# A change to a kernel

A Trainium2 kernel in raw Bass. Each change is traced through the code before it is run; then its result is given, and at the end why.

## The inputs

From the reference program:

~~~python
D_MODEL = 1024
BATCH = 1
SEQ = 2048
DEPTH = 1
DEC_BATCH = 8
DEC_SEQ = 8
PAST_LEN = 4096
PAGE_SIZE = 128
N_HEADS = 8
HEAD_DIM = 64
N_KV_HEADS = 2
ATTN_WIDTH = N_HEADS * HEAD_DIM
KV_WIDTH = N_KV_HEADS * HEAD_DIM
IDX_HEADS = 8
IDX_DIM = 64
IDX_ROPE_DIM = 32
TOPK_MAX = 256
CONV_CH = D_MODEL - ATTN_WIDTH
CONV_W = 31
D_FF = 2816
FFN_CONV_W = 3
PLE_DIM = 256
ROPE_THETA = 10000.0
EPS = 1e-6
Q_BLOCK = 128
NEG = -1e30
IN_Q = ATTN_WIDTH
IN_K = IN_Q + KV_WIDTH
IN_V = IN_K + KV_WIDTH
IN_QI = IN_V + IDX_HEADS * IDX_DIM
IN_KI = IN_QI + IDX_DIM
IN_WI = IN_KI + IDX_HEADS
D_IN = IN_WI + 2 * CONV_CH
kernel_name = 'hymba_dsa_conformer_convffn_step'
~~~

The reference program's inputs, by name, type and shape:

~~~text
x_prompt: float32 [1, 2048, 1024]
x_sample: float32 [8, 8, 1024]
p_prompt: float32 [1, 1, 2048, 256]
p_sample: float32 [1, 8, 8, 256]
cache_k: float32 [1, 320, 128, 2, 64]
cache_v: float32 [1, 320, 128, 2, 64]
cache_idx_k: float32 [1, 320, 128, 64]
state_conv: float32 [1, 8, 30, 512]
state_ffn_conv: float32 [1, 8, 2, 5632]
page_table: int32 [8, 32]
g_mix: float32 [1, 1024]
w_in: float32 [1, 1024, 2376]
g_idx_k: float32 [1, 64]
b_idx_k: float32 [1, 64]
w_dw: float32 [1, 31, 512]
b_dw: float32 [1, 512]
g_conv_ln: float32 [1, 512]
b_conv_ln: float32 [1, 512]
w_out: float32 [1, 1024, 1024]
g_ffn: float32 [1, 1024]
w_up: float32 [1, 1024, 5632]
w_ffn_conv: float32 [1, 3, 5632]
b_ffn_conv: float32 [1, 5632]
w_down: float32 [1, 2816, 1024]
g_ple: float32 [1, 1024]
w_ple_gate: float32 [1, 1024, 1024]
w_ple: float32 [1, 256, 1024]
g_final: float32 [1024]
~~~

## The kernel

This version passes the check below. Parts that the changes do not touch are left out, as marked.

~~~python
from contextlib import ExitStack
import numpy as np
import concourse.bass as bass
from concourse import mybir
F32 = mybir.dt.float32
BF16 = mybir.dt.bfloat16
I32 = mybir.dt.int32
ALU = mybir.AluOpType
ACT = mybir.ActivationFunctionType
AX_X = mybir.AxisListType.X
P = 128
D = 1024
KT_D = D // P
SEQ = 2048
DEC_B = 8
DEC_T = 8
NS = DEC_B * DEC_T
# ... lines 18 to 20 left out
HEADS = 8
# ... lines 22 to 27 left out
TILE = 512
N_TILES = SEQ // TILE
ALL = SEQ + NS
TOPK = 256
# ... lines 32 to 42 left out
ES = PAST + NS
class Counts:
    def __init__(self, eng):
        self.eng, self.n, self.loops = eng, {}, []
    def now(self, sem, off=0):
        v = self.n.get(sem.name, 0) + off
        for i, per in self.loops:
            if sem.name in per:
                v = i * per[sem.name] + v
        return v
    def next(self, sem, k=1):
        self.n[sem.name] = self.n.get(sem.name, 0) + k
        return self.now(sem)
class Turns:
    def __init__(self, counts, turns, per):
        self.c, self.turns, self.per = counts, turns, {s.name: k for s, k in per.items()}
    def __enter__(self):
        self.ctx = self.c.eng.Fori(0, self.turns)
        i = self.ctx.__enter__()
        self.start = dict(self.c.n)
        self.c.loops.append((i, self.per))
        return i
    def __exit__(self, kind, exc, tb):
        self.c.loops.pop()
        if kind is None:
            for s in set(self.c.n) | set(self.per):
                grown = self.c.n.get(s, 0) - self.start.get(s, 0)
                assert grown == self.per.get(s, 0), (s, grown, self.per.get(s, 0))
                self.c.n[s] = self.start.get(s, 0) + grown * self.turns
        return self.ctx.__exit__(kind, exc, tb)
def build(nc, a, out):
    ctx = ExitStack()
    with ctx:
        def sb(name, shape, dt=F32):
            return ctx.enter_context(nc.sbuf_tensor(name, shape, dt))
        def sem(name):
            return ctx.enter_context(nc.semaphore(name))
        H = sb("residual", [P, KT_D, TILE])
        RING = sb("weight_ring", [P, 2, 2048])
# ... lines 82 to 90 left out
        PLEIN = sb("ple_in", [P, 2, TILE])
        CAR = sb("ffn_carry", [P, 2 * FT, 2])
        CARS = sb("ffn_carry_sample", [P, 2 * FT, DEC_B * 2])
        WI = sb("idx_head_w", [P, SEQ // P, HEADS])
        WIS = sb("idx_head_w_sample", [P, HEADS // 2])
        MM = sb("const_mats", [P, 6, P])
        NDIAG = sb("neg_diag", [P, P], BF16)
        SELB = sb("neg_select", [NS, 4, P], BF16)
        CM = sb("causal", [P, 4, TILE], BF16)
        CMS = sb("causal_sample", [NS, NS], BF16)
        WV = sb("w_v_wi", [P, KT_D, P + HEADS])
        WPLE = sb("w_ple", [P, 2, D])
# ... lines 103 to 109 left out
        TINY = sb("tiny", [P, 4])
        NMAX = sb("neg_max", [P, HEADS])
        RSUM = sb("row_sum", [P, HEADS])
        RINV = sb("row_inv", [P, HEADS])
# ... lines 114 to 117 left out
        def view(at, shape, dt=F32):
            n = int(np.prod(shape))
# ... lines 120 to 122 left out
            if len(shape) == 2:
                v = v.rearrange("p (x y) -> p x y", x=shape[0])
            if len(shape) == 3:
                v = v.rearrange("p (x y z) -> p x y z", x=shape[0], y=shape[1])
# ... lines 127 to 129 left out
        KT = view(8192, [SEQ])
        KIT = view(10240, [SEQ])
        V = view(12288, [SEQ // P, P])
        Q = view(U0, [4, TILE])
        QI = view(U0 + 2048, [4, TILE])
        QS = view(U0 + 4096, [2, 4, P])
        SC = view(U0 + 5120, [SEQ])
        R = view(U0 + 7168, [2, TILE])
        NF = view(U0 + 8192, [SEQ], BF16)
        PR = view(U0 + 9216, [2, SEQ])
        PT = view(U0 + 13312, [2, TILE])
# ... lines 141 to 144 left out
        XCs = view(0, [KT_D, NS])
        XNs = view(512, [KT_D, NS])
        Qs = view(1024, [4, NS])
        QIs = view(1280, [4, NS])
        KTs = view(1536, [NS])
        KITs = view(1600, [NS])
        Vs = view(1664, [1, P])
        L0 = 1792
        KIS = view(L0, [4, PAST])
# ... lines 154 to 157 left out
        SCs = view(S0, [ES])
        SAs = SCs
        QZ = view(S0 + ES, [4, 4, P])
        NFs = view(S0 + ES, [ES], BF16)
        QF = view(S0 + ES + 2080, [4, P])
        QB = view(S0 + ES + 2592, [DEC_B, 64])
        Rs = view(S0 + ES + 3104, [2, TILE])
        PTs = view(S0 + ES + 4128, [2, TILE])
        AFs = view(U0, [FT, NS])
        UBs = view(U0 + FT * TILE, [2 * DEC_B * (DEC_T + 2)])
        TCs = view(U0 + FT * TILE + 1028, [2, NS])
        SLs = view(U0 + FT * TILE + 2052, [NS])
        PS = ctx.enter_context(nc.psum_tensor("ps", [P, 8, 512], F32))
        PP = [PS[:, b, :] for b in range(4)]
        AUX = PS[:, 4, :]
        NRM = PS[:, 5, :]
        TOK = PS[:, 6, :]
        S4 = PS[:, 4:8, :].rearrange("p b n -> p (b n)")
# ... lines 176 to 190 left out
        rope_done = sem("rope_done")
        sig_full = sem("glu_sigmoid_ready")
        glu_done = sem("glu_ready")
        conv_step = sem("conv_step")
        cc_full = sem("conv_centred")
        cn_full = sem("conv_scaled")
        cs_full = sem("conv_output_ready")
        tok_full = sem("token_major_ready")
        tok_used = sem("token_major_copied")
        pair_free = sem("pair_banks_free")
        up_in = sem("up_rows_ready")
        up_conv = sem("up_convolved")
        up_silu = sem("up_silu_ready")
        up_act = sem("up_product_ready")
        gate_sig = sem("gate_sigmoid_ready")
        ple_full = sem("ple_in_psum")
        gate_done = sem("gate_added")
        y_full = sem("y_ready")
        y_out = sem("y_stored")
# ... lines 210 to 216 stand in the diff
        nf_full = sem("selection_ready")
        m_full = sem("row_max_ready")
        s_exp = sem("exp_ready")
        sum_full = sem("row_inverse_ready")
        p_full = sem("probs_scaled")
        tr_full = sem("transposes_ready")
        pt_full = sem("probs_t_ready")
        pt_used = sem("probs_t_used")
        o_used = sem("attention_out_copied")
        pt_load = sem("page_table_loaded")
        ki_full = sem("idx_pages_loaded")
        k_full = sem("k_pages_loaded")
        v_full = sem("v_pages_loaded")
        zero_full = sem("spread_zeroed")
        qz_full = sem("sample_queries_spread")
        sc_full = sem("sample_scores_ready")
        hi_full = sem("upper_half_ready")
        dve_step = sem("dve_step")
        act_step = sem("act_step")
# ... lines 236 to 240 left out
        class Tile:
            def __init__(self, g):
                self.g = g
                self.sample = s = g == N_TILES
                self.n = NS if s else TILE
# ... lines 246 to 248 left out
                self.cols = slice(self.c0, self.c0 + self.n)
                self.m = NS if s else P
                self.blocks = self.n // self.m
                self.nch = g + 1
                self.e = self.nch * TILE
                self.xn = XNs if s else XN
                self.xc = XCs if s else XC
                self.q = Qs if s else Q
                self.qi = QIs if s else QI
                self.kt = KTs if s else KT[:, self.cols]
# ... lines 259 to 272 left out
        mat = {n: MM[:, k, :] for k, n in enumerate(("ones", "swap64", "swap32", "mean64", "mean512", "ident"))}
        @block.sync
        def _(sp):
# ... lines 276 to 278 left out
            def fetch(src, width, uses):
                s = item[0] % 2
                if n.loops or item[0] >= 2:
                    sp.wait_ge(mm_done, n.now(mm_done))
# ... lines 283 to 285 left out
            def stream(src, first, count, width, uses, before):
# ... lines 287 to 296 left out
                with Turns(n, count // 2, {mm_done: 2 * uses}) as i:
# ... lines 298 to 302 left out
            def pages(dst, src, i, first, done):
                page = sp.value_load(PTAB[0:1, bass.ds(i + first, 1)], min_val=0, max_val=src.shape[0] - 1)
                sp.dma_start(dst[:, bass.ds(i * PAGE, PAGE)], src[page, :, :]).then_inc(done, 16)
            for t in tiles:
# ... lines 307 to 314 left out
                if t.sample:
                    for bp in range(4):
                        if bp == 0:
                            sp.wait_ge(nf_full, BLOCKS + 1)
                        else:
                            sp.wait_ge(o_used, BLOCKS + bp)
                        with sp.Fori(0, 2 * N_PAGES) as i:
                            page = sp.value_load(PTAB[0:1, bass.ds(i + bp * 2 * N_PAGES, 1)], min_val=0,
                                                 max_val=a["k_t"].shape[0] - 1)
                            for dst, src, done in ((KB, a["k_t"], k_full), (VB, a["v_pages"], v_full)):
                                sp.dma_start(dst.rearrange("p s k -> p (s k)")[:, bass.ds(i * PAGE, PAGE)],
# ... lines 326 to 330 left out
        def _(pl):
            n = Counts(pl)
            for dst, name in ((MM, "mats"), (NDIAG, "ndiag"), (SELB, "selb"), (CM, "cm"), (CMS, "cms"),
# ... lines 334 to 337 left out
            pl.memset(TINY[:, :], 0.0)
# ... lines 339 to 341 left out
            for t in tiles:
# ... lines 343 to 350 left out
                pl.wait_ge(rope_done, 10 * g + 2)
# ... lines 352 to 354 left out
                pl.wait_ge(tok_used, 4 * g + t.blocks)
                if t.sample:
                    pl.dma_start(out["v"][cols, :], Vs[0:NS, 0, :]).then_inc(io_out, 16)
                else:
                    pl.dma_start(out["v"][cols, :].rearrange("(b p) n -> p b n", p=P),
                                 V[:, 4 * g:4 * g + 4, :]).then_inc(io_out, 16)
# ... lines 361 to 380 left out
                pl.sem_inc(tile_done, 1)
        @block.tensor
        def _(pe):
            n = Counts(pe)
            item, sqs, aux, toks, su = [0], [0], [0], [0], [0]
            mm = nc.tensor.matmul
            AUXB = [PS[:, 4, :], PS[:, 7, :]]
            def sum_squares(t, matrix, count):
                for k in range(count):
                    pe.wait_ge(sq_full, n.next(sq_full))
                    mm(NRM[:, 0:t.n], mat[matrix], SQ[:, sqs[0] % 2, 0:t.n], start=k == 0, stop=k == count - 1)\
# ... lines 392 to 398 left out
            def pair(t, banks, src):
                s = weights()
                w = RING[:, s, :].rearrange("p (m k n) -> p m k n", m=2, k=KT_D)
                for m in range(2):
                    for k in range(KT_D):
                        ins = mm(banks[m][:, 0:t.n], w[:, m, k, :], src[:, k, 0:t.n], start=k == 0,
                                 stop=k == KT_D - 1)
                    ins.then_inc(mm_done, 1)
            def to_aux(t, ready, matrix, src):
                pe.wait_ge(ready, n.next(ready))
                pe.wait_ge(aux_free, n.next(aux_free))
                mm(AUXB[aux[0] % 2][:, 0:t.n], mat[matrix], src, start=True, stop=True).then_inc(aux_full, 1)
                aux[0] += 1
            def in_proj(t):
                pe.wait_ge(xn_full, n.next(xn_full))
                banks = [PP[0:2], PP[2:4]]
# ... lines 415 to 431 left out
                            to_aux(t, raw_full, "swap32", RAW[:, m, 0:t.n])
                for b in range(t.blocks):
                    if toks[0]:
                        pe.wait_ge(tok_used, toks[0])
                    for k in range(KT_D):
                        ins = mm(TOK[0:t.m, 0:P + HEADS], t.xn[:, k, b * P:b * P + t.m], WV[:, k, :],
                                 start=k == 0, stop=k == KT_D - 1)
                    ins.then_inc(tok_full, 1)
                    toks[0] += 1
                pe.wait_ge(conv_step, 4 * CONV_W * (t.g + 1))
                pe.wait_ge(aux_free, n.next(aux_free))
                for j in range(4):
                    ins = mm(AUXB[aux[0] % 2][:, 0:t.n], mat["mean512"], t.xc[:, 4 + j, 0:t.n], start=j == 0,
                             stop=j == 3)
                ins.then_inc(aux_full, 1)
                aux[0] += 1
                sum_squares(t, "mean512", 4)
            def attention(t):
# ... lines 450 to 462 stand in the diff
                            u = h * nch + c
                            if u >= 4:
                                pe.wait_ge(s_read, n.now(s_read, u - 3))
# ... lines 466 to 512 stand in the diff
                pe.wait_ge(qz_full, 1)
                pe.wait_ge(ki_full, 16 * DEC_B * N_PAGES)
                base = n.now(s_read)
                def bank(u):
                    if u >= 4:
                        pe.wait_ge(s_read, base + u - 3)
                    return PS[:, 4 + u % 4, :]
                u = 0
                for hp in range(4):
                    for c in range(8):
                        S = bank(u)
                        for s in range(4):
                            ins = mm(S, QZ[:, hp, s, :], KIS[:, s, c * TILE:(c + 1) * TILE], start=s == 0,
                                     stop=s == 3)
                        ins.then_inc(s_full, 1)
                        u += 1
                    mm(bank(u)[:, 0:NS], QF[0:64, hp, :], KITs[0:64, :], start=True, stop=True).then_inc(s_full, 1)
                    u += 1
                pe.wait_ge(nf_full, BLOCKS + 1)
                for bp in range(4):
                    pe.wait_ge(k_full, 32 * N_PAGES * (bp + 1))
                    for c in range(9):
                        w = TILE if c < 8 else NS
                        S = bank(u)
                        u += 1
                        for b in range(2):
                            keys = KB[:, b, c * TILE:(c + 1) * TILE] if c < 8 else KTs[:, 0:NS]
                            mm(S[64 * b:64 * b + 64, 0:w], QB[:, 2 * bp + b, :], keys, start=True, stop=False,
                               skip_group_check=True)
                        mm(S[:, 0:w], SELB[:, bp, :], NFs[0:NS, c * TILE:c * TILE + w], start=False, stop=True,
                           skip_group_check=True).then_inc(s_full, 1)
                    pe.wait_ge(p_full, n.next(p_full))
                    pe.wait_ge(v_full, 32 * N_PAGES * (bp + 1))
                    if bp:
                        pe.wait_ge(o_used, BLOCKS + bp)
                    for c in range(9):
                        k4, w = (4, P) if c < 8 else (1, NS)
                        pe.wait_ge(pt_full, n.next(pt_full))
                        for k in range(k4):
                            at = c * TILE + k * P
                            ins = nc.tensor.transpose(PP[c % 2][0:w, k * P:(k + 1) * P], SAs[:, at:at + w],
                                                      mat["ident"])
                        ins.then_inc(tr_full, 1)
                        pe.wait_ge(pt_full, n.now(pt_full, 2))
                        for b in range(2):
                            for k in range(k4):
                                lhs = VB[:, b, (4 * c + k) * P:(4 * c + k + 1) * P] if c < 8 else Vs[0:NS, 0, :]
                                ins = mm(PP[2 + b][:, 0:64], lhs,
                                         PTs[0:w, c % 2, k * P + 64 * b:k * P + 64 * b + 64],
                                         start=c == 0 and k == 0, stop=c == 8)
                        ins.then_inc(pt_used, 1)
                pe.wait_ge(o_used, BLOCKS + 4)
            def pairs(t, src, count):
                pe.wait_ge(pair_free, n.now(pair_free, 2))
                base = item[0]
                with Turns(n, count // 2, {pair_free: 2, w_full[0]: 16, w_full[1]: 16}):
                    for p in range(2):
                        pe.wait_ge(pair_free, n.next(pair_free))
                        pair(t, PP[2 * p:2 * p + 2], src)
                item[0] = base + count
            def down(t):
                pe.wait_ge(pair_free, n.now(pair_free, 2))
                pe.wait_ge(up_act, 1 + UP_PAIRS * (t.g + 1))
                base = item[0]
                with Turns(n, KT_D // 2, {pair_free: 2, w_full[0]: 32, w_full[1]: 32}):
                    for m in range(2):
                        pe.wait_ge(pair_free, n.next(pair_free))
                        for half in range(2):
                            s = weights()
                            for k in range(HALF_FT):
                                ins = mm(PP[m][:, 0:t.n], RING[:, s, k * P:(k + 1) * P],
                                         t.af[:, half * HALF_FT + k, 0:t.n], start=half == 0 and k == 0,
                                         stop=half == 1 and k == HALF_FT - 1)
                            ins.then_inc(mm_done, 1)
                item[0] = base + DOWN_HALVES
            def gate(t):
                pe.wait_ge(pair_free, n.now(pair_free, 2))
                pe.wait_ge(xn_full, n.next(xn_full))
                for j in range(GATE_PAIRS):
                    if j:
                        pe.wait_ge(gate_done, 8 * t.g + 2 * j)
                    pair(t, PP[0:2], t.xn)
                    for m in range(2):
                        for k in range(2):
                            at = (2 * j + m) * P
                            ins = mm(PP[2 + m][:, 0:t.n], WPLE[:, k, at:at + P], PLEIN[:, k, 0:t.n], start=k == 0,
                                     stop=k == 1)
                    ins.then_inc(ple_full, 1)
            pe.wait_ge(c_full, 16 * 12)
            n.next(pt_full, 0)
# ... lines 603 to 619 left out
        def _(ac):
            n = Counts(ac)
            sqs, aux, toks = [0], [0], [0]
            A = nc.scalar
            AUXB = [PS[:, 4, :], PS[:, 7, :]]
            ac.sem_inc(pair_free, 2)
            ac.sem_inc(up_act, 1)
            ac.sem_inc(pt_full, 2)
            ac.sem_inc(sq_free, 2)
            def step(ins):
                ins.then_inc(act_step, 1)
                ac.wait_ge(act_step, n.next(act_step))
            def squares(t, src, count, ready=None):
                for k in range(count):
# ... lines 634 to 636 left out
                    A.activation(SQ[:, sqs[0] % 2, 0:t.n], src[:, k, 0:t.n], ACT.Square).then_inc(sq_full, 1)
                    sqs[0] += 1
            def std(t, src, scale):
                A.activation(RS[:, 0:t.n], src[:, 0:t.n], ACT.Sqrt, bias=EPSC[:, 0:1], scale=scale)\
                    .then_inc(rs_full, 1)
            def norm(t):
                squares(t, H, KT_D)
                ac.wait_ge(sq_free, n.now(sq_free, 2))
                std(t, NRM, 1.0 / D)
            def in_proj(t):
                g, w = t.g, t.n
                for m in range(2):
                    ac.wait_ge(mm_done, t.mm0 + 1 + m)
                    A.copy(RAW[:, m, 0:w], PP[m][:, 0:w]).then_inc(raw_full, 1)
                ac.wait_ge(cen_full, g + 1)
                A.activation(T3[:, 0:w], RAW[:, 1, 0:w], ACT.Square).then_inc(var_in, 1)
                ac.wait_ge(aux_full, 13 * g + 3)
                std(t, AUXB[(13 * g + 2) % 2], 1.0)
                for p in range(1, 5):
                    for m in range(2):
                        ac.wait_ge(mm_done, t.mm0 + 2 * p + m + 1)
                        ac.wait_ge(rope_done, 10 * g + 2 * p + m - 1)
                        A.mul(RAW[:, m, 0:w], PP[2 * (p % 2) + m][:, 0:w], 0.125 if p <= 2 else 1.0)\
                            .then_inc(raw_full, 1)
                for j in range(4):
                    ac.wait_ge(mm_done, t.mm0 + 10 + 2 * j + 2)
                    if j < 2:
                        ac.wait_ge(rope_done, 10 * g + 9 + j)
                    else:
                        ac.wait_ge(glu_done, 4 * g + j - 1)
                    A.activation(SG[:, j % 2, 0:w], PP[2 * ((j + 1) % 2) + 1][:, 0:w], ACT.Sigmoid)\
                        .then_inc(sig_full, 1)
                for b in range(t.blocks):
                    toks[0] += 1
                    ac.wait_ge(tok_full, toks[0])
                    at = 0 if t.sample else 4 * g + b
                    A.mul(WI[0:t.m, at, :], TOK[0:t.m, P:P + HEADS], WI_SCALE)
                    A.copy(Vs[0:NS, 0, :] if t.sample else V[:, at, :], TOK[0:t.m, 0:P]).then_inc(tok_used, 1)
                squares(t, t.xc[:, 4:8, :], 4, cc_full)
                ac.wait_ge(sq_free, n.now(sq_free, 2))
                std(t, NRM, 1.0)
                for j in range(4):
                    ac.wait_ge(cn_full, n.next(cn_full))
                    A.activation(t.xc[:, 4 + j, 0:w], t.xc[:, 4 + j, 0:w], ACT.Silu, bias=DWB[:, 2, j:j + 1],
                                 scale=DWB[:, 1, j:j + 1]).then_inc(cs_full, 1)
# ... lines 682 to 714 stand in the diff
                for s in range(4):
                    for half in range(2):
                        b = s + 4 * half
                        for h in range(2):
                            A.copy(QZ[64 * half:64 * half + 64, :, s, 64 * h + 8 * b:64 * h + 8 * b + 8],
                                   QIs[64 * h:64 * h + 64, :, 8 * b:8 * b + 8])
                for h in range(2):
                    A.copy(QF[0:64, :, 64 * h:64 * h + 64], QIs[64 * h:64 * h + 64, :, :])
                    A.copy(WIS[64 * h:64 * h + 64, :], WI[0:64, 0, h:HEADS:2])
                for kv in range(2):
                    for j in range(4):
                        at = 32 * kv + 8 * j
                        last = A.copy(QB[64 * kv:64 * kv + 64, :, at:at + 8],
                                      Qs[64 * kv:64 * kv + 64, j, :].rearrange("p (b t) -> p b t", b=DEC_B))
                last.then_inc(qz_full, 1)
                for u in range(36):
                    w = NS if u % 9 == 8 else TILE
                    ac.wait_ge(s_full, n.next(s_full))
                    ac.wait_ge(r_used, n.next(r_used))
                    A.activation(Rs[:, u % 2, 0:w], PS[:, 4 + u % 4, 0:w], ACT.Relu).then_inc(s_read, 1)
                ac.wait_ge(sc_full, 1)
                A.copy(HI[0:NS, :], SCs[NS:P, :]).then_inc(hi_full, 1)
                for bp in range(4):
                    for c in range(9):
                        w = TILE if c < 8 else NS
                        ac.wait_ge(s_full, n.next(s_full))
                        A.copy(SAs[:, c * TILE:c * TILE + w], PS[:, 4 + (36 + 9 * bp + c) % 4, 0:w])\
                            .then_inc(s_read, 1)
                    ac.wait_ge(m_full, n.next(m_full))
                    A.activation(SAs, SAs, ACT.Exp, bias=NMAX[:, 0:1], scale=1.0, accum_out=RSUM[:, 0:1])\
                        .then_inc(s_exp, 1)
                    for c in range(9):
                        w, k = (P, TILE) if c < 8 else (NS, P)
                        ac.wait_ge(tr_full, n.next(tr_full))
                        ac.wait_ge(pt_used, n.next(pt_used))
                        A.copy(PTs[0:w, c % 2, 0:k], PP[c % 2][0:w, 0:k]).then_inc(pt_full, 1)
                    ac.wait_ge(pt_used, n.now(pt_used, 2))
                    for b in range(2):
                        for kv in range(2):
                            r = slice(64 * kv, 64 * kv + 64)
                            at = 8 * (2 * bp + b)
                            last = A.copy(XCs[r, 0:4, at:at + 8],
                                          PP[2 + b][r, 32 * kv:32 * kv + 32].rearrange("p (j q) -> p j q", j=4))
# ... lines 758 to 763 stand in the diff
                        for m in range(2):
                            f = i * 4 + (2 * p + m)
                            ac.wait_ge(mm_done, f + (t.mm0 + MM_P + MM_O + 1))
                            src = t.seqs(PP[2 * p + m][:, 0:t.n])
                            state = car[:, bass.ds(f, 1), :].rearrange("p o (b t) -> p (o b) t", b=t.b)
                            A.copy(t.ub(m)[:, :, 0:2], state).then_inc(act_step, 1)
                            A.copy(t.ub(m)[:, :, 2:2 + t.t], src)
                            A.activation(t.tc[:, m, 0:t.n], PP[2 * p + m][:, 0:t.n], ACT.Identity,
                                         bias=FCW[:, bass.ds(f, 1), 3], scale=FCW[:, bass.ds(f, 1), 2])\
                                .then_inc(up_in, 1)
                            ac.wait_ge(act_step, n.next(act_step))
                            A.copy(TINY[:, 3:4], TINY[:, 2:3])
                            ins = A.copy(state, src[:, :, t.t - 2:t.t])
                            if m:
                                ins.then_inc(pair_free, 1)
                        ac.wait_ge(up_conv, n.next(up_conv))
                        A.activation(t.sl[:, 0:t.n], t.tc[:, 0, 0:t.n], ACT.Silu).then_inc(up_silu, 1)
            def gate(t):
                for k in range(KT_D):
# ... lines 783 to 785 left out
                    A.activation(SG[:, k % 2, 0:t.n], PP[k % 2][:, 0:t.n], ACT.Sigmoid).then_inc(gate_sig, 1)
# ... lines 787 to 808 left out
        def _(ve):
            n = Counts(ve)
            aux, ropes = [0], [0]
            W = nc.vector
            AUXB = [PS[:, 4, :], PS[:, 7, :]]
            ve.sem_inc(aux_free, 2)
            ve.sem_inc(r_used, 2)
            ve.sem_inc(pt_used, 2)
            def step(ins):
                ins.then_inc(dve_step, 1)
                ve.wait_ge(dve_step, n.next(dve_step))
            def rstd(t):
                ve.wait_ge(rs_full, n.next(rs_full))
                step(W.reciprocal(RS[:, 0:t.n], RS[:, 0:t.n]))
            def norm(t, which):
                rstd(t)
                for k in range(KT_D):
                    ins = W.scalar_tensor_tensor(out=t.xn[:, k, 0:t.n], in0=H[:, k, 0:t.n],
                                                 scalar=GAIN[:, which, k:k + 1], in1=RS[:, 0:t.n], op0=ALU.mult,
                                                 op1=ALU.mult)
                return ins
# ... lines 830 to 833 left out
            def rope(t, raw, table, dst):
                w = t.n
                if ropes[0]:
                    ve.wait_ge(rope_done, ropes[0])
                ropes[0] += 1
                W.tensor_tensor(T1[:, 0:w], raw, ROPE[:, table, 0:w], ALU.mult)
                S = next_aux()
                W.tensor_tensor(T2[:, 0:w], S[:, 0:w], ROPE[:, table + 1, 0:w], ALU.mult).then_inc(aux_free, 1)
                n.next(aux_free)
                ve.wait_ge(aux_free, n.now(aux_free, 2))
                W.tensor_tensor(dst, T1[:, 0:w], T2[:, 0:w], ALU.add).then_inc(rope_done, 1)
            def in_proj(t):
                g, w = t.g, t.n
                if t.sample or g:
                    if not t.sample:
                        W.tensor_copy(GLU.rearrange("p (j t) -> p j t", j=4)[:, :, 0:CONV_W - 1],
# ... lines 850 to 853 left out
                S = next_aux()
                W.tensor_tensor(RAW[:, 1, 0:w], RAW[:, 1, 0:w], S[:, 0:w], ALU.subtract).then_inc(cen_full, 1)
# ... lines 856 to 859 left out
                W.reciprocal(RS[:, 0:w], RS[:, 0:w]).then_inc(aux_free, 1)
                n.next(aux_free)
                ve.wait_ge(aux_free, n.now(aux_free, 2))
                W.tensor_tensor(RAW[:, 1, 0:w], RAW[:, 1, 0:w], RS[:, 0:w], ALU.mult).then_inc(aux_free, 1)
                n.next(aux_free)
                ve.wait_ge(aux_free, n.now(aux_free, 2))
                W.tensor_scalar(RAW[:, 1, 0:w], RAW[:, 1, 0:w], IDXLN[:, 0:1], IDXLN[:, 1:2], ALU.mult, ALU.add)\
# ... lines 867 to 874 left out
                for j in range(4):
                    ve.wait_ge(sig_full, n.next(sig_full))
                    ve.wait_ge(mm_done, t.mm0 + 10 + 2 * j + 1)
                    W.tensor_tensor(t.glu(j)[:, :, CONV_W - 1:], t.seqs(PP[2 * ((j + 1) % 2)][:, 0:w]),
                                    t.seqs(SG[:, j % 2, 0:w]), ALU.mult).then_inc(glu_done, 1)
                ve.wait_ge(glu_done, 4 * (g + 1))
                for j in range(4):
                    W.tensor_scalar(t.seqs(t.xc[:, 4 + j, 0:w]), t.glu(j)[:, :, 0:t.t], DWW[:, j, 0:1],
                                    DWB[:, 0, j:j + 1], ALU.mult, ALU.add).then_inc(conv_step, 1)
                n.next(conv_step, 4)
                with Turns(n, CONV_W - 1, {conv_step: 4}) as tap:
                    for j in range(4):
                        ve.wait_ge(conv_step, n.next(conv_step) + (-4))
                        W.scalar_tensor_tensor(out=t.seqs(t.xc[:, 4 + j, 0:w]), in0=t.glu(j)[:, :, bass.ds(tap + 1, t.t)],
                                               scalar=DWW[:, j, bass.ds(tap + 1, 1)],
                                               in1=t.seqs(t.xc[:, 4 + j, 0:w]), op0=ALU.mult, op1=ALU.add)\
                            .then_inc(conv_step, 1)
                ve.wait_ge(conv_step, n.now(conv_step))
                S = next_aux()
                for j in range(4):
                    W.tensor_tensor(t.xc[:, 4 + j, 0:w], t.xc[:, 4 + j, 0:w], S[:, 0:w], ALU.subtract)\
                        .then_inc(cc_full, 1)
                ve.wait_ge(rs_full, n.next(rs_full))
                W.reciprocal(RS[:, 0:w], RS[:, 0:w]).then_inc(aux_free, 1)
                n.next(aux_free)
                ve.wait_ge(aux_free, n.now(aux_free, 2))
                for j in range(4):
                    W.tensor_tensor(t.xc[:, 4 + j, 0:w], t.xc[:, 4 + j, 0:w], RS[:, 0:w], ALU.mult)\
                        .then_inc(cn_full, 1)
            def accumulate(first, S, relu, weight, lag):
                ve.wait_ge(s_read, n.next(s_read))
                n.next(r_used)
                if first:
                    W.tensor_scalar(S, relu, weight, None, ALU.mult).then_inc(r_used, 1)
# ... lines 909 to 928 stand in the diff
                                       op0=ALU.is_lt, op1=ALU.max).then_inc(nf_full, 1)
# ... lines 930 to 956 stand in the diff
                    c, hp = u % 9, u // 9
                    w = TILE if c < 8 else NS
                    accumulate(hp == 0, SCs[:, c * TILE:c * TILE + w], Rs[:, u % 2, 0:w], WIS[:, hp:hp + 1], 9)
                ve.wait_ge(r_used, n.now(r_used, 2))
# ... lines 961 to 967 stand in the diff
                    ve.wait_ge(s_exp, n.next(s_exp))
                    W.reciprocal(RINV[:, 0:1], RSUM[:, 0:1]).then_inc(sum_full, 1)
                    ve.wait_ge(sum_full, n.next(sum_full))
                    W.tensor_scalar(SAs, SAs, RINV[:, 0:1], None, ALU.mult).then_inc(p_full, 1)
            def add_to_residual(t, count, mm_off, uses, bank):
                with Turns(n, count // 2, {}) as i:
                    for p in range(2):
                        for m in range(2):
                            k = i * 4 + (2 * p + m)
                            ve.wait_ge(mm_done, k + (t.mm0 + mm_off + 1))
                            h = H[:, bass.ds(k, 1), 0:t.n].rearrange("p o n -> p (o n)")
                            ins = W.tensor_tensor(h, h, PP[2 * p + m][:, 0:t.n], ALU.add)
                        ins.then_inc(pair_free, 1)
            def add_down(t):
                with Turns(n, KT_D // 2, {}) as i:
                    for m in range(2):
                        k = i * 2 + m
                        ve.wait_ge(mm_done, i * 4 + (t.mm0 + MM_P + MM_O + MM_UP + 2 * m + 2))
                        h = H[:, bass.ds(k, 1), 0:t.n].rearrange("p o n -> p (o n)")
                        W.tensor_tensor(h, h, PP[m][:, 0:t.n], ALU.add).then_inc(pair_free, 1)
            def up(t):
                w = t.n
                with Turns(n, UP_PAIRS, {up_in: 2, dve_step: 2, up_silu: 1}) as f:
                    for m in range(2):
# ... lines 992 to 994 left out
                        step(W.scalar_tensor_tensor(out=tc, in0=t.ub(m)[:, :, 1:1 + t.t],
                                                    scalar=FCW[:, bass.ds(k, 1), 1], in1=tc, op0=ALU.mult,
                                                    op1=ALU.add))
                        ins = W.scalar_tensor_tensor(out=tc, in0=t.ub(m)[:, :, 0:t.t],
                                                     scalar=FCW[:, bass.ds(k, 1), 0], in1=tc, op0=ALU.mult,
                                                     op1=ALU.add)
                    ins.then_inc(up_conv, 1)
                    ve.wait_ge(up_silu, n.next(up_silu))
                    W.tensor_tensor(t.af[:, bass.ds(f, 1), 0:w].rearrange("p o n -> p (o n)"), t.sl[:, 0:w],
                                    t.tc[:, 1, 0:w], ALU.mult).then_inc(up_act, 1)
            def gate(t):
                w = t.n
                for k in range(KT_D):
# ... lines 1008 to 1013 left out
                    step(W.tensor_tensor(prod, SG[:, k % 2, 0:w], PP[2 + k % 2][:, 0:w], ALU.mult))
                    W.tensor_tensor(H[:, k, 0:w], H[:, k, 0:w], prod, ALU.add).then_inc(gate_done, 1)
# ... lines 1016 to 1034 left out
def constants():
    pos = np.concatenate([np.arange(SEQ), np.tile(PAST + np.arange(DEC_T), DEC_B)]).astype(np.float32)
    d = np.arange(P) % HD
    def table(width):
# ... lines 1039 to 1041 left out
        turned = (d < width)[:, None]
        sign = np.where(d < half, np.float32(-1), np.float32(1))[:, None]
        return (np.where(turned, np.cos(ang), np.float32(1)).astype(np.float32),
                np.where(turned, np.sin(ang) * sign, np.float32(0)).astype(np.float32))
# ... lines 1046 to 1057 left out
    selb = np.zeros((NS, 4, P), np.float32)
# ... lines 1059 to 1064 left out
    r, c = np.arange(NS)[:, None], np.arange(NS)[None, :]
    cms = np.where((r // DEC_T == c // DEC_T) & (c % DEC_T <= r % DEC_T), 0.0, NEG).astype(f32)
    return {"rope": rope, "mats": mats, "ndiag": ndiag, "selb": selb, "cm": cm, "cms": cms}
def layout(x):
    def feat(v):
        v = np.asarray(v)
        return np.moveaxis(v.reshape(v.shape[:-1] + (-1, P)), -1, 0)
    def tokens(pr, sa):
        v = np.concatenate([pr.reshape(SEQ, -1), sa.reshape(NS, -1)], 0)
        return v.T.reshape(-1, P, ALL).transpose(1, 0, 2)
    def pairs(w, cols):
        v = w[:, cols.reshape(-1)].reshape(w.shape[0] // P, P, -1, 2, P)
        return v.transpose(2, 1, 3, 0, 4).reshape(-1, P, 2 * w.shape[0])
# ... lines 1078 to 1085 left out
    heads = np.concatenate([np.concatenate([64 * j + ar, 64 * (j + 4) + ar]) for j in range(4)])
    out_rows = np.concatenate([heads, 512 + np.arange(512)])
# ... lines 1088 to 1092 left out
    def unpair(v):
        v = v.reshape(v.shape[:-1] + (2, FT, P))
        v = np.moveaxis(v, -1, 0)
        return np.swapaxes(v, -1, -2).reshape(v.shape[:-2] + (2 * FT,))
# ... lines 1097 to 1120 left out
def kernel(**inputs):
# ... lines 1122 to 1125 left out
    for name, v in layout({k: np.asarray(v) for k, v in inputs.items()}).items():
        v = np.ascontiguousarray(v)
        arrays[f"in_{name}"] = v
        a[name] = nc.dram_tensor(f"in_{name}", v.shape, mybir.dt.from_np(v.dtype), kind="ExternalInput").ap()
    for name, shape in OUTS.items():
# ... lines 1131 to 1147 left out
~~~

## The check

Each version is built for the chip and then run in the instruction-level simulator with its race detector on. The run must end, and the outputs must be finite and agree with the reference within bounds. A version can fail by a data race, a semaphore race, a deadlock, NaN or inf, wrong values, a read of memory that it has not written, or a refusal by the build. The simulator fills memory that was never written with NaN and refuses most reads of bytes that still belong to an earlier tile.

## Change 1, to the kernel above

~~~diff
--- before.py
+++ after.py
@@ -210,7 +210,9 @@
         io_out = sem("stores")
         car_in = sem("ffn_state_loaded")
         tile_done = sem("tile_done")
-        qs_full = sem("queries_staged")
+        qs_full = sem("idx_queries_staged")
+        qh_full = sem("head_queries_staged")
+        carrier = sem("wait_carrier")
         s_full = sem("scores_in_psum")
         s_read = sem("scores_read")
         r_used = sem("relu_used")
@@ -450,13 +452,8 @@
                 nch = t.nch
                 units = nch * HEADS
                 depth = {1: 4, 2: 2, 3: 1, 4: 1}[nch]
-                pe.wait_ge(cn_full, 4 * (t.g + 1))
-                pe.wait_ge(tok_used, 4 * (t.g + 1))
-                with Turns(n, 4, {qs_full: 1, s_read: units, nf_full: 1, s_exp: HEADS, p_full: HEADS,
-                                  pt_full: units, o_used: 1}):
+                def index():
                     pe.wait_ge(qs_full, n.next(qs_full))
-                    if t.g:
-                        pe.wait_ge(s_exp, n.now(s_exp))
                     for h in range(HEADS):
                         r = slice(64 * (h % 2), 64 * (h % 2) + 64)
                         for c in range(nch):
@@ -466,47 +463,58 @@
                             mm(PS[:, 4 + u % 4, :], QS[r, 1, h // 2, :], KIT[r, c * TILE:(c + 1) * TILE],
                                start=True, stop=True).then_inc(s_full, 1)
                     n.next(s_read, units)
-                    pe.wait_ge(nf_full, n.next(nf_full))
-                    def scores(h):
-                        j, kv = h // 2, h % 2
-                        r = slice(64 * kv, 64 * kv + 64)
-                        if h >= depth:
-                            pe.wait_ge(s_exp, n.now(s_exp, h - depth + 1))
-                        for c in range(nch):
-                            S = PS[:, 4 + (h * nch % 4 if nch < 3 else 0) + c, :]
-                            mm(S, QS[r, 0, j, :], KT[r, c * TILE:(c + 1) * TILE], start=True, stop=False)
-                            ins = mm(S, NDIAG[:, :], NF[:, c * TILE:(c + 1) * TILE], start=False, stop=True)
-                        ins.then_inc(s_full, 1)
-                    def values(h):
-                        j, kv = h // 2, h % 2
-                        pe.wait_ge(p_full, n.next(p_full))
-                        O = PP[2][64 * kv:64 * kv + 64, j * P:(j + 1) * P]
-                        def turn(c):
-                            pe.wait_ge(pt_full, n.now(pt_full, h * nch + c + 1))
-                            for k in range(4):
-                                kc = 4 * c + k
-                                ins = nc.tensor.transpose(PP[(h * nch + c) % 2][:, k * P:(k + 1) * P],
-                                                          PR[:, h % 2, kc * P:(kc + 1) * P], mat["ident"])
-                            ins.then_inc(tr_full, 1)
-                        turn(0)
-                        for c in range(nch):
-                            if c + 1 < nch:
-                                turn(c + 1)
-                            u = h * nch + c
-                            pe.wait_ge(pt_full, n.now(pt_full, u + 3))
-                            for k in range(4):
-                                ins = mm(O, V[:, 4 * c + k, 64 * kv:64 * kv + 64], PT[:, u % 2, k * P:(k + 1) * P],
-                                         start=c == 0 and k == 0, stop=c == nch - 1 and k == 3)
-                            ins.then_inc(pt_used, 1)
+                def scores(h):
+                    j, kv = h // 2, h % 2
+                    r = slice(64 * kv, 64 * kv + 64)
+                    if h == 0:
+                        pe.wait_ge(nf_full, n.next(nf_full))
+                        pe.wait_ge(qh_full, n.next(qh_full))
+                        pe.wait_ge(s_read, n.now(s_read))
+                    if h >= depth:
+                        pe.wait_ge(s_exp, n.now(s_exp, h - depth + 1))
+                    for c in range(nch):
+                        S = PS[:, 4 + (h * nch % 4 if nch < 3 else 0) + c, :]
+                        mm(S, QS[r, 0, j, :], KT[r, c * TILE:(c + 1) * TILE], start=True, stop=False)
+                        ins = mm(S, NDIAG[:, :], NF[:, c * TILE:(c + 1) * TILE], start=False, stop=True)
+                    ins.then_inc(s_full, 1)
+                def values(h):
+                    j, kv = h // 2, h % 2
+                    pe.wait_ge(p_full, n.next(p_full))
+                    O = PP[2][64 * kv:64 * kv + 64, j * P:(j + 1) * P]
+                    def turn(c):
+                        pe.wait_ge(pt_full, n.now(pt_full, h * nch + c + 1))
+                        for k in range(4):
+                            kc = 4 * c + k
+                            ins = nc.tensor.transpose(PP[(h * nch + c) % 2][:, k * P:(k + 1) * P],
+                                                      PR[:, h % 2, kc * P:(kc + 1) * P], mat["ident"])
+                        ins.then_inc(tr_full, 1)
+                    turn(0)
+                    for c in range(nch):
+                        if c + 1 < nch:
+                            turn(c + 1)
+                        u = h * nch + c
+                        pe.wait_ge(pt_full, n.now(pt_full, u + 3))
+                        for k in range(4):
+                            ins = mm(O, V[:, 4 * c + k, 64 * kv:64 * kv + 64], PT[:, u % 2, k * P:(k + 1) * P],
+                                     start=c == 0 and k == 0, stop=c == nch - 1 and k == 3)
+                        ins.then_inc(pt_used, 1)
+                def heads():
+                    scores(0)
                     for h in range(HEADS):
-                        scores(h)
-                        if h:
-                            values(h - 1)
-                    values(HEADS - 1)
+                        if h + 1 < HEADS:
+                            scores(h + 1)
+                        values(h)
                     n.next(s_exp, HEADS)
                     n.next(pt_full, units)
-                    n.next(o_used)
-                    pe.wait_ge(o_used, n.now(o_used))
+                    pe.wait_ge(o_used, n.next(o_used))
+                pe.wait_ge(cn_full, 4 * (t.g + 1))
+                pe.wait_ge(tok_used, 4 * (t.g + 1))
+                index()
+                with Turns(n, 3, {qs_full: 1, qh_full: 1, s_read: units, nf_full: 1, s_exp: HEADS, p_full: HEADS,
+                                  pt_full: units, o_used: 1}):
+                    heads()
+                    index()
+                heads()
             def sample_attention(t):
                 pe.wait_ge(cn_full, 4 * (t.g + 1))
                 pe.wait_ge(tok_used, 4 * t.g + 1)
@@ -682,33 +690,35 @@
             def attention(t):
                 nch = t.nch
                 units = nch * HEADS
-                ac.wait_ge(rope_done, 10 * (t.g + 1))
-                with Turns(n, 4, {s_full: units + HEADS, r_used: units, m_full: HEADS, tr_full: units,
-                                  pt_used: units}) as i:
-                    A.copy(QS[:, 1, :, :], QI[:, :, bass.ds(i * P, P)])
-                    A.copy(QS[:, 0, :, :], Q[:, :, bass.ds(i * P, P)]).then_inc(qs_full, 1)
+                def index(i):
+                    A.copy(QS[:, 1, :, :], QI[:, :, bass.ds(i * P, P)]).then_inc(qs_full, 1)
                     for u in range(units):
                         ac.wait_ge(s_full, n.next(s_full))
                         ac.wait_ge(r_used, n.next(r_used) + (1 if nch == 1 else 0))
                         A.activation(R[:, u % 2, :], PS[:, 4 + u % 4, :], ACT.Relu).then_inc(s_read, 1)
-                    def turned(h):
-                        for c in range(nch):
-                            u = h * nch + c
-                            ac.wait_ge(tr_full, n.next(tr_full))
-                            ac.wait_ge(pt_used, n.next(pt_used))
-                            A.copy(PT[:, u % 2, :], PP[u % 2][:, :]).then_inc(pt_full, 1)
+                def heads(i):
+                    A.copy(QS[:, 0, :, :], Q[:, :, bass.ds(i * P, P)]).then_inc(qh_full, 1)
                     for h in range(HEADS):
                         n.next(s_full)
                         ac.wait_ge(m_full, n.next(m_full))
                         S = PS[:, 4 + (h * nch % 4 if nch < 3 else 0):8, :].rearrange("p b n -> p (b n)")[:, 0:t.e]
                         A.activation(PR[:, h % 2, 0:t.e], S, ACT.Exp, bias=NMAX[:, h:h + 1], scale=1.0,
                                      accum_out=RSUM[:, h:h + 1]).then_inc(s_exp, 1)
-                        if h:
-                            turned(h - 1)
-                    turned(HEADS - 1)
+                        for c in range(nch):
+                            u = h * nch + c
+                            ac.wait_ge(tr_full, n.next(tr_full))
+                            ac.wait_ge(pt_used, n.next(pt_used))
+                            A.copy(PT[:, u % 2, :], PP[u % 2][:, :]).then_inc(pt_full, 1)
                     ac.wait_ge(pt_used, n.now(pt_used, 2))
                     A.copy(XC[:, 0:4, bass.ds(i * P, P)], PP[2].rearrange("p (j q) -> p j q", j=4))\
                         .then_inc(o_used, 1)
+                ac.wait_ge(rope_done, 10 * (t.g + 1))
+                index(0)
+                with Turns(n, 3, {s_full: units + HEADS, r_used: units, m_full: HEADS, tr_full: units,
+                                  pt_used: units}) as i:
+                    heads(i)
+                    index(i + 1)
+                heads(3)
             def sample_attention(t):
                 ac.wait_ge(zero_full, 1)
                 ac.wait_ge(rope_done, 10 * (t.g + 1))
@@ -758,6 +768,7 @@
                     last.then_inc(o_used, 1)
             def up(t):
                 car = CARS if t.sample else CAR
+                A.preload_act_table(ACT.Silu)
                 with Turns(n, UP_PAIRS // 2, {up_act: 2, up_conv: 2, act_step: 4}) as i:
                     for p in range(2):
                         ac.wait_ge(up_act, n.next(up_act))
@@ -909,20 +920,24 @@
                 else:
                     W.scalar_tensor_tensor(out=S, in0=relu, scalar=weight, in1=S, op0=ALU.mult, op1=ALU.add)\
                         .then_inc(r_used, 1)
-            def select(S, mask, last, nf):
+            ROUNDS = TOPK // 8
+            def mask_scores(S, mask, last):
+                ve.wait_ge(r_used, n.now(r_used, 2))
                 e = S.shape[-1]
-                ve.wait_ge(r_used, n.now(r_used, 2))
                 W.tensor_tensor(S[:, e - last:e], S[:, e - last:e], mask, ALU.add).then_inc(dve_step, 1)
                 n.next(dve_step)
+            def take_eights(S, rounds):
                 m8 = M8[0:S.shape[0], :]
-                with Turns(n, TOPK // 8, {dve_step: 2}):
+                with Turns(n, rounds, {dve_step: 2}):
                     ve.wait_ge(dve_step, n.now(dve_step))
-                    W.tensor_copy(TINY[:, 1:2], TINY[:, 0:1])
+                    ve.sem_inc(carrier, 1)
                     W.max(m8, S).then_inc(dve_step, 1)
                     ve.wait_ge(dve_step, n.next(dve_step))
-                    W.tensor_copy(TINY[:, 1:2], TINY[:, 0:1])
+                    ve.sem_inc(carrier, 1)
                     W.match_replace(S, m8, S, TAKEN).then_inc(dve_step, 1)
                     n.next(dve_step)
+            def not_selected(S, mask, last, nf):
+                e = S.shape[-1]
                 ve.wait_ge(dve_step, n.now(dve_step))
                 step(W.tensor_scalar(nf, S, TAKEN * 0.9, None, ALU.is_gt))
                 W.scalar_tensor_tensor(out=nf[:, e - last:e], in0=mask, scalar=-1.0, in1=nf[:, e - last:e],
@@ -930,27 +945,41 @@
             def attention(t):
                 nch = t.nch
                 units = nch * HEADS
-                with Turns(n, 4, {s_read: units, r_used: units, dve_step: 2 * (TOPK // 8) + 2,
-                                  s_full: units + HEADS, s_exp: HEADS, sum_full: HEADS}) as i:
+                S = SC[:, 0:t.e]
+                def mask(i):
+                    return CM[:, bass.ds(i, 1), :].rearrange("p o n -> p (o n)")
+                def index(i):
                     for u in range(units):
                         c = u % nch
                         wcol = WI[:, bass.ds(i + 4 * t.g, 1), u // nch]
                         accumulate(u < nch, SC[:, c * TILE:(c + 1) * TILE], R[:, u % 2, :], wcol, nch)
-                    select(SC[:, 0:t.e], CM[:, bass.ds(i, 1), :].rearrange("p o n -> p (o n)"), TILE, NF[:, 0:t.e])
-                    n.next(s_full, units)
-                    def inverse(h):
+                    mask_scores(S, mask(i), TILE)
+                def heads(rounds):
+                    for h in range(HEADS):
+                        ve.wait_ge(s_full, n.next(s_full))
+                        SP = PS[:, 4 + (h * nch % 4 if nch < 3 else 0):8, :].rearrange("p b n -> p (b n)")
+                        W.tensor_reduce(NMAX[:, h:h + 1], SP[:, 0:t.e], AX_X, ALU.max, negate=True)\
+                            .then_inc(m_full, 1)
+                        if rounds:
+                            take_eights(S, rounds[0])
                         ve.wait_ge(s_exp, n.next(s_exp))
                         W.reciprocal(RINV[:, h:h + 1], RSUM[:, h:h + 1]).then_inc(sum_full, 1)
                         ve.wait_ge(sum_full, n.next(sum_full))
                         W.tensor_scalar(PR[:, h % 2, 0:t.e], PR[:, h % 2, 0:t.e], RINV[:, h:h + 1], None, ALU.mult)\
                             .then_inc(p_full, 1)
-                    for h in range(HEADS):
-                        ve.wait_ge(s_full, n.next(s_full))
-                        S = PS[:, 4 + (h * nch % 4 if nch < 3 else 0):8, :].rearrange("p b n -> p (b n)")[:, 0:t.e]
-                        W.tensor_reduce(NMAX[:, h:h + 1], S, AX_X, ALU.max, negate=True).then_inc(m_full, 1)
-                        if h:
-                            inverse(h - 1)
-                    inverse(HEADS - 1)
+                        if rounds:
+                            take_eights(S, rounds[1])
+                index(0)
+                take_eights(S, ROUNDS)
+                not_selected(S, mask(0), TILE, NF[:, 0:t.e])
+                with Turns(n, 3, {s_read: units, r_used: units, dve_step: 2 * ROUNDS + 2,
+                                  s_full: units + HEADS, s_exp: HEADS, sum_full: HEADS}) as i:
+                    n.next(s_full, units)
+                    index(i + 1)
+                    heads((1, ROUNDS // HEADS - 1))
+                    not_selected(S, mask(i + 1), TILE, NF[:, 0:t.e])
+                n.next(s_full, units)
+                heads(None)
             def sample_attention(t):
                 ve.wait_ge(qz_full, 1)
                 for u in range(36):
@@ -961,7 +990,9 @@
                 ve.engine_nop().then_inc(sc_full, 1)
                 ve.wait_ge(hi_full, 1)
                 step(W.tensor_tensor(SCs[0:NS, :], SCs[0:NS, :], HI[0:NS, :], ALU.add))
-                select(SCs[0:NS, :], CMS[:, :], NS, NFs[0:NS, :])
+                mask_scores(SCs[0:NS, :], CMS[:, :], NS)
+                take_eights(SCs[0:NS, :], ROUNDS)
+                not_selected(SCs[0:NS, :], CMS[:, :], NS, NFs[0:NS, :])
                 for bp in range(4):
                     ve.wait_ge(s_read, n.next(s_read, 9))
                     W.tensor_reduce(NMAX[:, 0:1], SAs, AX_X, ALU.max, negate=True).then_inc(m_full, 1)
~~~

### Trace

1. Hunks in order.
 - Semaphores: `qs_full` is renamed; `qh_full` and `carrier` are new.
 - PE attention: split into `index()` and `heads()`. Order is `index()`, then three trips of `heads()` and `index()`, then `heads()`. Touches banks 4-7, PP[0..2], QS, NF, `s_full`, `s_read`, `nf_full`, `s_exp`, `o_used`.
 - ACT attention: the QS copy is split (half 1 posts `qs_full`, half 0 posts `qh_full`). Order is `index(0)`, three trips of `heads(i)` and `index(i + 1)`, then `heads(3)`. The PT copies now follow the exp of the same head.
 - ACT `up`: `A.preload_act_table(ACT.Silu)` is added.
 - DVE `select`: becomes `mask_scores`, `take_eights`, `not_selected`; the TINY copies become `ve.sem_inc(carrier, 1)`.
 - DVE attention: `index(0)`, 32 rounds, `not_selected`, then three trips of `index(i + 1)`, `heads(...)`, `not_selected`, then `heads(None)`.
 - DVE sample attention: calls the three parts in sequence.

2. Do the `Turns` counts balance, so that the assert in `__exit__` holds? On DVE, a trip gives `dve_step` 1 from `mask_scores`, 2 × (1 + 3) × 8 = 64 from the rounds (`ROUNDS // HEADS - 1` = 32 // 8 − 1 = 3), and 1 from `step`: 66, equal to `2 * ROUNDS + 2`. `s_full` gets `units` by `n.next(s_full, units)` plus 8. `s_read` and `r_used` get `units`; `s_exp` and `sum_full` get 8. On ACT, `heads` gives 8 to `s_full` and `m_full` and `units` to `tr_full` and `pt_used`; `index` gives `units` to `s_full` and `r_used`. On PE each of the eight listed counts is met by one `heads` plus one `index`. The assert is satisfied on all three engines.

3. New operands. `CM[:, bass.ds(0, 1), :]` with a Python integer, and `bass.ds(3 * P, P)`, are static slices in range (384 to 512 of 512). `sem_inc` is already used on the vector engine by `ve.sem_inc(aux_free, 2)`. `carrier` is never waited on, so no wait can be met by a wrong increment. The Trainium skill does not say what `preload_act_table` needs; it does say that a set load costs time, and the printed line writes no tensor.

4. First trip for tile g = 0: `nch` = 1, `units` = 8, `depth` = 4. ACT `index(0)` copies QI into QS half 1 and posts `qs_full` 1. PE issues eight matmuls into banks 4,5,6,7,4,5,6,7; for u ≥ 4 it waits `s_read` ≥ u − 3. ACT reads each bank, posting `s_read` up to 8. For u = 0 it waits `r_used` ≥ 2, met by `ve.sem_inc(r_used, 2)`; for u = 1 it waits 3, met by DVE's first accumulate. DVE `index(0)` waits `s_read` 1 to 8 in turn. All eight complete, so `s_read` = 8.

5. DVE then runs `mask_scores`, the 32 rounds and `not_selected`. Is SC read before the previous write has finished? Each round has `ve.wait_ge(dve_step, n.now(dve_step))` ahead of `W.max` and another ahead of `W.match_replace`, and `not_selected` opens with the same wait. Dropping the TINY copies leaves these waits in place. `nf_full` becomes 1.

6. PE enters its loop with `heads()`. `scores(0)` waits `nf_full` 1, `qh_full` 1 and `s_read` ≥ 8. All are met, as ACT's `heads(0)` starts with the half-0 copy that posts `qh_full`. Bank 4 is therefore free of relu reads when it is rewritten. `s_full` reaches 9, `scores(1)` makes it 10, and `values(0)` waits `p_full` ≥ 1.

7. ACT in trip 0 of its loop: `heads(0)`, h = 0, executes `ac.wait_ge(m_full, n.next(m_full))`, so `m_full` ≥ 1. The only printed attention line on DVE that posts it here is the `W.tensor_reduce(NMAX[:, h:h + 1], ...)` inside DVE's `heads`.

8. DVE in trip 0 of its loop: does it reach that reduce? Its order is `n.next(s_full, units)` (bookkeeping only), then `index(i + 1)`, then `heads(...)`. `index(1)` begins with `accumulate`, whose first line is `ve.wait_ge(s_read, n.next(s_read))`. The count after `index(0)` is 8 and i = 0, so the wait is `s_read` ≥ 9.

9. Who could raise `s_read` to 9? In the attention of a prompt tile it is posted only by the ACT relu in `index`. The ninth post belongs to ACT's `index(i + 1)` with i = 0, which stands after `heads(i)` in ACT's program. ACT is at `m_full` ≥ 1 in `heads(0)`. PE likewise issues the second index matmuls only after `heads()`, which ends on `pe.wait_ge(o_used, n.next(o_used))`, and it is held earlier at `p_full` ≥ 1.

10. Could an engine pass its own wait and go ahead? The Trainium skill, in its PSUM page, states that ScalarE and VectorE queues are strict FIFO; each of these waits also stands in its engine's own instruction stream ahead of the post it blocks. So the cycle is closed: DVE waits for `s_read` 9 from ACT; ACT waits for `m_full` 1 from DVE; PE waits for `p_full` 1 from DVE. No extra credit exists: the initial increments cover `r_used`, `pt_used`, `pt_full`, `aux_free`, `sq_free`, `pair_free` and `up_act`, none of them `s_read` or `m_full`.

11. Is an earlier race possible? QS half 0 is written by ACT while PE may read half 1, which are disjoint columns. NF is written for the first time here, after which `nf_full` orders PE's read. Removing `if t.g: pe.wait_ge(s_exp, ...)` matters only for reuse of banks 4-7 by a later index pass. In the new order such a pass follows `o_used` of a `heads()`, which ACT posts after all eight exps. Nothing in the first block before the stall appears unordered.

12. Remaining places. NF being rewritten by `not_selected(i + 1)` would come after the `s_exp` wait of head 7, so after PE's last use of NF. In the shorter ACT sequence, the exp of h + 1 follows the PT copies of h; PE issues `scores(h + 1)` ahead of `values(h)`, which fits. The sample tile's calls keep their original order, with no interleaving. None of these runs before the stall.

13. Weighing: the prompt loop stops in its first trip on tile 0 on every schedule, because DVE wants the next block's indices before the current block's heads while PE and ACT run the heads first. A builder refusal of `preload_act_table` is the remaining doubt, with no printed line behind it. The forecast is a deadlock.

Verdict before the run: it deadlocks (chance of passing: 3 in 100).

### Result

The version deadlocked.

~~~text
DeadlockException: Deadlock detected!
simulate(): machine quiescent with 7 timeline(s) still parked — deadlock:
  Core 0: DVE waits for ACT, ACT waits for DVE.
  The program has branches, so an instruction said to be still to come may never run.
  Core 0: DVE is stuck at I-16410 (FusedRegOps, just before kernel.py:919): scores_read (Sem142) is 8 and must be >= 9. ACT I-7609 (Activation, kernel.py:698) would add 1, but comes 38 instructions after I-7531, where ACT is stuck; 223 more instructions would add to it.
  Core 0: ACT is stuck at I-7531 (Activation, kernel.py:705): row_max_ready (Sem145) is 0 and must be >= 1. DVE I-11493 (TensorReduce, kernel.py:961) would add 1, but comes 27 instructions after I-16410, where DVE is stuck; 67 more instructions would add to it.
  Core 0: PE is stuck at I-1245 (EventSemaphore, just before kernel.py:488): probs_scaled (Sem148) is 0 and must be >= 1. DVE I-11518 (TensorScalarPtr, kernel.py:968) would add 1, but comes 40 instructions after I-16410, where DVE is stuck; 67 more instructions would add to it.
  Core 0: PL is stuck at I-874 (DMACopy, kernel.py:374): y_ready (Sem133) is 0 and must be >= 1. DVE I-12205 (TensorScalarPtr, kernel.py:837) would add 1, but comes 350 instructions after I-16410, where DVE is stuck; 4 more instructions would add to it.
  Core 0: SP is stuck at I-16226 (FusedRegOps, just before kernel.py:287): weight_tile_multiplied (Sem105) is 18 and must be >= 20. PE I-1522 (Matmult, kernel.py:406) would add 1, but comes 206 instructions after I-1245, where PE is stuck; 171 more instructions would add to i
~~~

## Trying a fix

Steps 8 to 10 found it: DVE at `scores_read` 8 of 9, ACT at `row_max_ready` 0, PE at `probs_scaled` 0; SP's message is cut. Interleaved rounds need `index(i + 1)` first, so PE and ACT must swap, with bank reuse guarded and DVE's `s_full` count shifted by `units`.

~~~diff
--- before.py
+++ after.py
@@ -513,6 +513,7 @@
                 with Turns(n, 3, {qs_full: 1, qh_full: 1, s_read: units, nf_full: 1, s_exp: HEADS, p_full: HEADS,
                                   pt_full: units, o_used: 1}):
+                    pe.wait_ge(s_read, n.now(s_read))
+                    index()
                     heads()
-                    index()
                 heads()
             def sample_attention(t):
@@ -717,6 +718,6 @@
                 with Turns(n, 3, {s_full: units + HEADS, r_used: units, m_full: HEADS, tr_full: units,
                                   pt_used: units}) as i:
+                    index(i + 1)
                     heads(i)
-                    index(i + 1)
                 heads(3)
             def sample_attention(t):
@@ -971,4 +972,5 @@
                             take_eights(S, rounds[1])
                 index(0)
+                n.next(s_full, units)
                 take_eights(S, ROUNDS)
                 not_selected(S, mask(0), TILE, NF[:, 0:t.e])
@@ -979,5 +981,4 @@
                     heads((1, ROUNDS // HEADS - 1))
                     not_selected(S, mask(i + 1), TILE, NF[:, 0:t.e])
-                n.next(s_full, units)
                 heads(None)
             def sample_attention(t):
~~~

All three engines now run the next index pass before the current heads, so the ninth `s_read` comes before any wait for `m_full`. The added `s_read` wait protects banks 4-7 when two index passes are adjacent. DVE's first head waits for `s_full` 17 on tile 0, after both passes; per-trip totals are unchanged. The remaining risk is a hidden race in the newly reached interleaved rounds or at `preload_act_table`; a pass is more likely. Chance of passing: 82 in 100.

The patched version passed the check.

The run confirms the order: every prompt tile now passes its loop, and the check ends clean (the patched version was not run on a chip). The patch cures the fault and keeps the interleaved rounds. The `s_full` shift and the added `s_read` wait were not tested alone. That wait matters at most in the first trip: in later trips `o_used` already follows those relus.

## Why change 1 failed

The rule shows in the messages, which place each missing post some instructions after the wait where its engine is stuck: a `wait_ge` holds everything after it in its engine's own stream. Before the change, one trip on PE, ACT and DVE ran index, selection and heads of the same block in the same order, so no post stood behind a wait that needed it.

A chip would hang as well: the cycle lies in the program's semaphores, with no credit to break it (chip not run).

The trace in hindsight. Steps 7 to 10 decided it, and they hold. Recounted: 1 + 64 + 1 = 66 for `dve_step`; the eight PE counts balance; `r_used` waits of 2 and 3; `s_full` 9 and 10 before PE stops. Balanced totals, as in step 2, do not show that a wait inside the trip has the right target: with `index` first, DVE's head waits would have been `units` too low.

Step 13's doubt, a builder refusal of `A.preload_act_table(ACT.Silu)`, had no printed line behind it, as that step says; the build accepted it, and the patched version ran through `up` and passed. Step 11 allows for PE reading QS half 1 during the half-0 copy; that overlap cannot occur in the first block, since the copy follows ACT's wait for `s_full` 8, but the step's conclusion stands. Its remark that a later index pass follows `o_used` holds for the failing order; in the patched version the second pass of a tile comes before any heads of that tile. The last sentence of step 12 is too wide: PE issues `scores(1)` ahead of `values(0)` before the stall, as step 6 has it.

To carry over. When a loop is software-pipelined across several engines, write out each engine's order of the two phases from the first trip on, and check that no post an engine awaits lies behind a wait that needs, directly or through other engines, a post which the awaiting engine makes only after its own wait. When the phases swap, recount absolute semaphore targets and the bank-reuse waits.
